# A change to a kernel

A Trainium2 kernel in Tile. Each change is traced through the code before it is run; then its result is given, and at the end why.

## The inputs

From the reference program:

~~~python
D_MODEL = 1024
BATCH = 1
SEQ = 512
DEPTH = 2
GRID_W = 64
CTX_LEN = 256
N_BRANCH = 3
N_MOD = 6
ATTN_HEADS = D_MODEL // 256
ATTN_HD = 64
ATTN_VD = 2 * ATTN_HD
ATTN_W = ATTN_HEADS * ATTN_VD
QBLOCK = 128
ROPE_BASE = 10000.0
ROPE_AXIS_DIM = ATTN_HD // 2
ROPE_FREQS = ROPE_AXIS_DIM // 2
LAMBDA_INIT_BASE = 0.8
LAMBDA_INIT_AMP = 0.6
LAMBDA_INIT_RATE = 0.3
POOL_WINDOWS = (2, 4, 8, 16)
POOL_GROUPS = len(POOL_WINDOWS)
POOL_W = D_MODEL // 2
POOL_GC = POOL_W // POOL_GROUPS
HYENA_W = D_MODEL // 2
HYENA_ORDER = 2
HYENA_SHORT = 3
HYENA_BANDS = 16
HYENA_EMB = 2 * HYENA_BANDS + 1
HYENA_FFN = 64
HYENA_FAST_DECAY = 0.3
HYENA_SLOW_DECAY = 1.5
HYENA_TARGET = 1e-2
FFN_HIDDEN = -(-(8 * D_MODEL) // (3 * 256)) * 256
Q0 = 0
K0 = Q0 + ATTN_W
V0 = K0 + ATTN_W
P0 = V0 + ATTN_W
H0 = P0 + POOL_W
G0 = H0 + (HYENA_ORDER + 1) * HYENA_W
IN_W = G0 + N_BRANCH * D_MODEL
EPS = 1e-6
kernel_name = 'hybrid_diffattn_pool_hyena_dit'
~~~

The reference program's inputs, by name, type and shape:

~~~text
x: float32 [1, 512, 1024]
c: float32 [1, 1024]
ctx: float32 [1, 256, 1024]
c_ctx: float32 [1024]
w_mod: float32 [2, 1024, 6144]
b_mod: float32 [2, 6144]
norm1_g: float32 [2, 1024]
norm2_g: float32 [2, 1024]
w_in: float32 [2, 1024, 6656]
lam_qk: float32 [2, 4, 64]
subln_g: float32 [2, 128]
w_attn_o: float32 [2, 512, 1024]
w_pool: float32 [2, 4, 128, 128]
pool_scale: float32 [2, 512]
w_pool_o: float32 [2, 512, 1024]
w_short: float32 [2, 3, 1536]
b_short: float32 [2, 1536]
hf_w1: float32 [2, 33, 64]
hf_b1: float32 [2, 64]
hf_freq1: float32 [2, 64]
hf_w2: float32 [2, 64, 64]
hf_b2: float32 [2, 64]
hf_freq2: float32 [2, 64]
hf_w3: float32 [2, 64, 2048]
hy_bias: float32 [2, 2, 512]
w_hy_o: float32 [2, 512, 1024]
w_out: float32 [2, 1024, 1024]
w_ffn_in: float32 [2, 1024, 5632]
w_ffn_out: float32 [2, 2816, 1024]
final_g: float32 [1024]
~~~

## The kernel

This version passes the check below. Parts that the changes do not touch are left out, as marked.

~~~python
import math
from contextlib import ExitStack
import numpy as np
import concourse.bass as bass
import concourse.tile as tile
from concourse import mybir
from concourse._compat import with_exitstack
F32 = mybir.dt.float32
F32R = mybir.dt.float32r
AF = mybir.ActivationFunctionType
ALU = mybir.AluOpType
AX = mybir.AxisListType
P = 128
D = 1024
L = 512
C = 256
T = L + C
KD = 8
FH = 22
HEADS = 4
EPS = 1e-6
WIN = (2, 4, 8, 16)
PADC = 8
MAGIC = 12582912.0
INV2PI = 0.15915494309189535
PI_LO = 3.1415925
# ... lines 27 to 30 left out
NCOL = 121
FFN_PARTS = ((6, 6, 5, 5), (8, 7, 7))
GF = (((1, 1, 0), (0, 1, 1)) * 3 + ((1, 1, 1), (1, 2, 2)), ((2, 1, 2), (2, 1, 2), (2, 1, 2), (2, 2, 2)))
GF0 = (2, 0)
def constants():
# ... lines 36 to 49 left out
    rope = np.zeros((P, 2, L), f)
# ... lines 51 to 53 left out
        rope[p, 0] = np.cos(a)
        rope[p, 1] = np.sin(a) * (-1.0 if (q % 32) < 16 else 1.0)
# ... lines 56 to 61 left out
    bands = np.linspace(1e-4, 15, 16, dtype=np.float64).astype(f)
    q0 = 0
    for n, base in ((L, 0), (C, L)):
        t01 = np.linspace(0.0, 1.0, n, dtype=np.float64).astype(f)
        tr = np.arange(n, dtype=f)
        an = (f(2.0 * math.pi) * tr)[:, None] * bands[None, :] / f(n)
        zz = np.concatenate([t01[:, None], np.cos(an), np.sin(an)], -1).astype(f)
        ex = np.exp(-t01[:, None] * deltas[None, :]).astype(f)
        nb = n // P
        z[:, 0, base:base + n] = zz.T
# ... lines 72 to 74 left out
        for m in range(-nb, nb):
            if m >= 0:
                v = ex[128 * m:128 * (m + 1)]
            else:
                t = 128 * (-m) - np.arange(P)
                v = np.where((t < n)[:, None], ex[np.minimum(t, n - 1)], 0.0)
            i = m + nb
            dec[q0 + i // 2, :, i % 2, :] = v
        q0 += nb
    c["zt"] = z
    c["dec"] = np.ascontiguousarray(dec.reshape(6, P, 2, 4, P).transpose(0, 3, 1, 2, 4))
# ... lines 86 to 108 left out
    def tiles(w, n):
        k, m = w.shape[1] // P, w.shape[2] // n
        return np.ascontiguousarray(w.reshape(-1, k, P, m, n).transpose(0, 3, 2, 1, 4)).reshape(-1, m, P, k * n)
# ... lines 112 to 122 left out
def build(ctx: ExitStack, tc: tile.TileContext, io: dict, out: bass.AP, dbg=None):
    nc = tc.nc
    V, A, PE, SP, G = nc.vector, nc.scalar, nc.tensor, nc.sync, nc.gpsimd
    cst = ctx.enter_context(tc.tile_pool(name="cst", bufs=1))
    sm = ctx.enter_context(tc.tile_pool(name="sm", bufs=4))
    wp = ctx.enter_context(tc.tile_pool(name="wp", bufs=2))
    keep = ctx.enter_context(tc.tile_pool(name="keep", bufs=1))
    dr = ctx.enter_context(tc.tile_pool(name="dr", bufs=1, space=bass.MemoryType.DRAM))
    uid = [0]
    def nm(s):
        uid[0] += 1
        return f"{s}{uid[0]}"
    ph = {}
    def phase(name, **tags):
        st = ExitStack()
        ph["pool"] = st.enter_context(tc.tile_pool(name=name, bufs=1, reuse_waits="tile"))
        ph["tags"] = tags
        return st
    def PT(tag, n, shape, dt=F32):
        size, cnt = ph["tags"][tag]
        assert int(np.prod(shape[1:])) * 4 <= size, (tag, n, shape)
        return ph["pool"].tile(shape, dt, tag=tag, name=nm(n), bufs=cnt)
    def TA(n, dt=F32R, shape=None):
        return keep.tile(shape or [P, T], dt, tag="a", name=nm(n), bufs=16)
    def TH(n, dt=F32):
        return keep.tile([P, T], dt, tag="h", name=nm(n), bufs=8)
    def TP(n, dt=F32, shape=None):
        return PT("p", n, shape or [P, min(ph["tags"]["p"][0] // 4, T)], dt)
    def TB(n, dt=F32, shape=None):
        return PT("b", n, shape or [P, 512], dt)
    def FB(tag, n, dt=F32, shape=None):
        return PT(tag if tag in ph["tags"] else "b", n, shape or [P, 512], dt)
    def SM(n, w, bufs=4):
        return sm.tile([P, w], F32, tag=f"sm{w}x{bufs}", name=nm(n), bufs=bufs)
    def CT(n, shape, dt=F32):
        return cst.tile(shape, dt, tag=n, name=n)
    ps = {}
    def open_psum(layer):
        st = ExitStack()
        ps["pool"] = st.enter_context(tc.tile_pool(name=f"ps{layer}", bufs=4, space=bass.MemoryType.PSUM))
        ps["layer"] = layer
        return st
    def PX(n="x"):
        return ps["pool"].tile([P, 512], F32, tag="x", name=nm(n), bufs=4)
    LAT, CTX = (0, L), (L, C)
    HALF = ((0, 256), (256, 256))
    class Acc:
        def __init__(self, rng):
            self.rng = rng
            if ps["layer"] == 0:
                t = ps["pool"].tile([P, 1024], F32, tag="d", name=nm("d"), bufs=2)
                self.aps = [t[:, c:c + n] for c, n in rng]
                end = rng[-1][0] + rng[-1][1]
                self.whole = [(t[:, rng[0][0]:end], rng[0][0], end - rng[0][0])]
            else:
                t = ps["pool"].tile([P, 512], F32, tag="d", name=nm("d"), bufs=4)
                self.aps = [t[:, c:c + n] if c < L else PX("dx")[:, 0:n] for c, n in rng]
                self.whole = [(a, c, n) for a, (c, n) in zip(self.aps, rng)]
        def segs(self):
            return [(a, c, n) for a, (c, n) in zip(self.aps, self.rng)]
        def pieces(self):
            return self.whole
    def split_to(hi, lo, src):
        A.copy(hi, src)
        V.tensor_tensor(out=lo, in0=src, in1=hi.bitcast(F32), op=ALU.subtract)
    ahead = [0]
    def units(src, K, mts, xs, rng, evict):
        per = 2 if K <= 4 else 1
        def step(m):
            n = K * per * P
            raw = wp.tile([P, 1024], F32, tag="wr", name=nm("wr"), bufs=3)
            SP.dma_start(out=raw[:, 0:n], in_=src(m))
            wh = wp.tile([P, 1024], F32R, tag="wh", name=nm("wh"), bufs=2)
            wl = wp.tile([P, 1024], F32R, tag="wl", name=nm("wl"), bufs=2)
# ... lines 197 to 199 left out
            for j in range(per):
                acc = Acc(rng)
                for k in range(K):
                    for pi, (w, xi) in enumerate(((wh, 0), (wh, 1), (wl, 0))):
                        c0 = (k * per + j) * P
                        for o, c, nn in acc.segs():
                            PE.matmul(o, w[:, c0:c0 + P], x[k][xi][:, c:c + nn],
                                      start=(k == 0 and pi == 0), stop=(k == K - 1 and pi == 2))
                evict(m + j, acc)
        return [lambda m=m: step(m) for m in mts]
    def rstd(src, n, inv_n, name):
        t = SM(name + "t", n)
        V.tensor_scalar(out=t[:], in0=src, scalar1=inv_n, scalar2=EPS, op0=ALU.mult, op1=ALU.add)
        s = SM(name + "s", n)
        A.activation(s[:], t[:], AF.Sqrt)
        r = SM(name + "r", n)
        V.reciprocal(r[:], s[:])
        q = SM(name + "q", n)
        V.tensor_tensor(out=q[:], in0=r[:], in1=r[:], op=ALU.mult)
        V.tensor_tensor(out=q[:], in0=q[:], in1=t[:], op=ALU.mult)
        V.tensor_scalar(out=q[:], in0=q[:], scalar1=-0.5, scalar2=1.5, op0=ALU.mult, op1=ALU.add)
        r2 = SM(name + "z", n)
        V.tensor_tensor(out=r2[:], in0=r[:], in1=q[:], op=ALU.mult)
        return r2
    def spread(r, j0, n):
        dg = TB("dg")
        for j in range(n):
            V.tensor_scalar(out=dg[:, j * P:(j + 1) * P], in0=ident[:], scalar1=r[:, j0 + j:j0 + j + 1],
                            scalar2=None, op0=ALU.mult)
        o = PX("sp")
        PE.matmul(o[:, 0:n * P], ones[:], dg[:, 0:n * P], start=True, stop=True)
        return o[:, 0:n * P]
    def sumsq_add(st, hk, c0, n):
        cs = slice(c0, c0 + n)
        if c0 not in st:
            st[c0] = keep.tile([P, L], F32, tag="ssq", name=nm("ssq"), bufs=2)
            A.activation(st[c0][:, 0:n], hk[:, cs], AF.Square)
        else:
            sq = TB("sq")
            A.activation(sq[:, 0:n], hk[:, cs], AF.Square)
            V.tensor_tensor(out=st[c0][:, 0:n], in0=st[c0][:, 0:n], in1=sq[:, 0:n], op=ALU.add)
    def stats(src, n):
        o = PX("st")
        for j in range(n):
            PE.matmul(o[:, j:j + 1], src[:, j * P:(j + 1) * P], ones[:, 0:1], start=True, stop=True)
        return o[:, 0:n]
    def norm_range(hs, st, rng, g, sh, a):
        c0, n = rng
        s = 0 if c0 < L else 1
        r = rstd(stats(st[c0], n // P), n // P, 1.0 / D, "n")
        b = spread(r, 0, n // P)
        cs = slice(c0, c0 + n)
        for k in range(KD):
            if len(a) <= k:
                a.append((TA("ah"), TA("al")))
            hi, lo = a[k]
            t = TB("nt")
            V.scalar_tensor_tensor(out=t[:, 0:n], in0=hs[k][:, cs], scalar=g[s][:, k:k + 1], in1=b,
                                   op0=ALU.mult, op1=ALU.mult)
            A.activation(hi[:, cs], t[:, 0:n], AF.Identity, bias=sh[s][:, k:k + 1])
            V.scalar_tensor_tensor(out=lo[:, cs], in0=t[:, 0:n], scalar=sh[s][:, k:k + 1],
                                   in1=hi[:, cs].bitcast(F32), op0=ALU.add, op1=ALU.subtract)
    cols = [CT(f"cols{l}", [P, NCOL]) for l in range(2)]
    mods = [CT(f"mod{l}", [P, 48, 2]) for l in range(2)]
    cact = CT("cact", [P, 8, 2])
    def first_norm(hs, more):
        o = PX("mo")
        ov = o[:, 0:16].rearrange("p (m v) -> p m v", v=2)
        acc = [[TB("ma") for _ in range(2)] for _ in range(2)]
        big = PT("kl", "xt", [P, 3, 1024])
        xt = [big[:, i] for i in range(3)] + [PT("u", "xt", [P, 1024])[:] for _ in range(2)]
        xt.append(PT("kc", "xt", [P, 1024])[:])
        ss = SM("ss", 24)
        sr = SM("sr", 6)
        for i in range(8):
            if i == 2:
                for j in range(6):
                    src = io["x"][0, j * P:(j + 1) * P] if j < 4 else io["ctx"][0, (j - 4) * P:(j - 3) * P]
                    SP.dma_start(out=xt[j], in_=src)
            hv = [TA("wm", F32, [P, 512]) for _ in range(2)]
            for h in range(2):
                SP.dma_start(out=hv[h][:], in_=io["w_mod_first"][0, 8 + i, :, h * 512:(h + 1) * 512])
            src = io["w_mod"][0][i * P:(i + 1) * P, 0:1024]
            if i < 7:
                t = PT("y", "wm", [P, 1024]) if i < 4 else wp.tile([P, 1024], F32, tag="wr", name=nm("wr"), bufs=3)
                SP.dma_start(out=t[:], in_=src)
                rows = [t[:, 0:512], t[:, 512:1024]]
            else:
                rows = [PT("mh", "wm", [P, 512])[:] for _ in range(2)]
                for h in range(2):
                    SP.dma_start(out=rows[h], in_=src[:, h * 512:(h + 1) * 512])
            for k in range(8):
                PE.matmul(ov[:, i, :], hv[k // 4][:, (k % 4) * P:(k % 4 + 1) * P], cact[:, k, :],
                          start=(k == 0), stop=(k == 7))
            for v in range(2):
                for h in range(2):
                    if i == 0:
                        V.tensor_scalar(out=acc[v][h][:], in0=rows[h], scalar1=cact[:, i, v:v + 1], scalar2=None,
                                        op0=ALU.mult)
                    else:
                        V.scalar_tensor_tensor(out=acc[v][h][:], in0=rows[h], scalar=cact[:, i, v:v + 1],
                                               in1=acc[v][h][:], op0=ALU.mult, op1=ALU.add)
            if i == 2:
                for j in range(6):
                    sq = ps["pool"].tile([P, 1024], F32, tag="d", name=nm("d"), bufs=2)
                    for q in range(4):
                        qs = slice(q * 256, q * 256 + 256)
                        A.activation(sq[:, qs], xt[j][:, qs], AF.Square, accum_out=ss[:, j * 4 + q:j * 4 + q + 1])
            if i == 2:
                V.tensor_reduce(out=sr[:], in_=ss[:].rearrange("p (j q) -> p j q", q=4), axis=AX.X, op=ALU.add)
                r = rstd(sr[:], 6, 1.0 / D, "n")
                for j in range(6):
                    V.tensor_scalar(out=xt[j], in0=xt[j], scalar1=r[:, j:j + 1], scalar2=None, op0=ALU.mult)
                for k in range(8):
                    tp = Acc([LAT, CTX])
                    for j in range(6):
                        ap, c0, _ = tp.segs()[j // 4]
                        PE.transpose(ap[:, j * P - c0:(j + 1) * P - c0], xt[j][:, k * P:(k + 1) * P], ident[:])
                    for ap, c0, n in tp.pieces():
                        A.copy(hs[k][:, c0:c0 + n], ap)
        for v in range(2):
            for m in range(8):
                PE.matmul(o[:, 16 + v * 8 + m:17 + v * 8 + m], acc[v][m // 4][:, (m % 4) * P:(m % 4 + 1) * P],
                          ones[:, 0:1], start=True, stop=True)
        for v in range(2):
            V.tensor_tensor(out=mods[0][:, 8:16, v], in0=ov[:, :, v], in1=cols[0][:, R_BM + 8:R_BM + 16],
# ... lines 326 to 330 left out
        for k in range(8):
            hi, lo = TA("ah"), TA("al")
            for s, (c0, n) in enumerate((LAT, CTX)):
# ... lines 334 to 337 left out
                V.tensor_tensor(out=lo[:, cs], in0=hs[k][:, cs], in1=hi[:, cs].bitcast(F32), op=ALU.subtract)
            a.append((hi, lo))
        return a
    def mod_steps(l, n, nv):
        for hf in range(2):
            acc = [FB("fl", "ma") for _ in range(nv)]
            for k in range(8):
# ... lines 345 to 347 left out
                for v in range(nv):
                    sc = cact[:, k, v:v + 1]
                    if k == 0:
                        V.tensor_scalar(out=acc[v][:], in0=raw[:], scalar1=sc, scalar2=None, op0=ALU.mult)
                    else:
                        V.scalar_tensor_tensor(out=acc[v][:], in0=raw[:], scalar=sc, in1=acc[v][:],
                                               op0=ALU.mult, op1=ALU.add)
                if k < 7:
                    yield False, nv
            o = PX("mo")
            for v in range(nv):
                for m in range(4):
                    PE.matmul(o[:, v * 4 + m:v * 4 + m + 1], acc[v][:, m * P:(m + 1) * P], ones[:, 0:1],
                              start=True, stop=True)
            m0 = n * 8 + hf * 4
            for v in range(nv):
                V.tensor_tensor(out=mods[l][:, m0:m0 + 4, v], in0=o[:, v * 4:v * 4 + 4],
                                in1=cols[l][:, R_BM + m0:R_BM + m0 + 4], op=ALU.add)
            yield True, nv
    background = []
    whole = [True]
    def step():
        while background:
            try:
                whole[0], cost = next(background[0])
                return cost
            except StopIteration:
                background.pop(0)
        return None
    def pump(n=1):
        while n > 0:
            c = step()
            if c is None:
                return
            n -= c
    def settle():
        while not whole[0]:
            step()
    def finish(n=0):
        while len(background) > n and step() is not None:
            pass
    def norm_cols(l, which, nv):
        sc = 1 if which == 0 else 4
        r = R_N1 if which == 0 else R_N2
        g, sh = [], []
        for v in range(nv):
            t = CT(nm(f"g{l}{which}{v}"), [P, 8])
            V.scalar_tensor_tensor(out=t[:], in0=mods[l][:, sc * 8:sc * 8 + 8, v], scalar=1.0,
                                   in1=cols[l][:, r:r + 8], op0=ALU.add, op1=ALU.mult)
            s = CT(nm(f"s{l}{which}{v}"), [P, 8])
            V.tensor_copy(s[:], mods[l][:, (sc - 1) * 8:sc * 8, v])
            g.append(t)
            sh.append(s)
        return g, sh
    HY0 = dict(fm=(3072, 4), mh=(3072, 2), b=(2048, 10), y=(4096, 4), w=(4096, 1), u=(6144, 2),
               kl=(14336, 1), kc=(6144, 1))
    HY1 = dict(fm=(2048, 4), b=(2048, 13), y=(4096, 4), u=(6144, 2), kl=(14336, 2))
    psum = open_psum(0)
    pst = phase("hyena0", **HY0)
    SP.dma_start(out=cact[:], in_=io["cc"])
    SP.dma_start(out=cols[0][:], in_=io["cols"][0])
    ident = CT("ident", [P, P])
    SP.dma_start(out=ident[:], in_=io["ident"])
    ones = CT("ones", [P, P])
    V.memset(ones[:], 1.0)
    A.activation(cact[:], cact[:], AF.Silu)
    dfth, dftl, idfth, idftl = (CT(n, [P, 2, P], F32R) for n in ("dfth", "dftl", "idfth", "idftl"))
    idft = CT("idft", [P, 2, P])
    sgn = CT("sgn", [P, 2])
    def transforms():
        dft = TB("dftraw")
        SP.dma_start(out=dft[:, 0:256], in_=io["dft"].rearrange("p r f -> p (r f)"))
        SP.dma_start(out=idft[:], in_=io["idft"])
        SP.dma_start(out=sgn[:], in_=io["sgn"])
        split_to(dfth[:].rearrange("p r f -> p (r f)"), dftl[:].rearrange("p r f -> p (r f)"), dft[:, 0:256])
        split_to(idfth[:], idftl[:], idft[:])
    def sin_of(dst, src, b, f):
        w = src.shape[1]
        x, t = FB("fx", "sx")[:, 0:w], FB("fx", "sn")[:, 0:w]
        V.tensor_scalar(out=x, in0=src, scalar1=b, scalar2=f, op0=ALU.add, op1=ALU.mult)
        V.tensor_scalar(out=t, in0=x, scalar1=INV2PI, scalar2=MAGIC, op0=ALU.mult, op1=ALU.add)
        V.tensor_scalar(out=t, in0=t, scalar1=-MAGIC, scalar2=None, op0=ALU.add)
        for cc in (C1, C2, C3):
            V.scalar_tensor_tensor(out=x, in0=t, scalar=-cc, in1=x, op0=ALU.mult, op1=ALU.add)
        V.tensor_scalar(out=x, in0=x, scalar1=PI_LO, scalar2=-PI_LO, op0=ALU.min, op1=ALU.max)
        A.activation(dst, x, AF.Sin)
    def mlp_steps(l, res):
        W = T if l == 0 else L
        rng = [LAT, CTX] if l == 0 else [LAT]
        z = [FB("fx", "z", F32, [P, W]) if l else PT("fm", "z", [P, W]) for _ in range(2)]
        for d in range(2):
            SP.dma_start(out=z[d][0:33, 0:W], in_=io["zt"][:, d, 0:W])
# ... lines 440 to 442 left out
        SP.dma_start(out=w12[64:128, 1, :], in_=io["hf_w2"][l])
        w3 = PT("w", "w3", [P, 2, 512])
        cl = cols[l]
        yield False, 0
        h = z
        for i in range(2):
            acc = [(PX("ml")[:, 0:n], c0, n) for c0, n in rng]
            for d in range(2):
                rs = slice(64 * d, 64 * d + 64)
                ks = rs if i else slice(0, 33)
                for o, c0, nn in acc:
                    PE.matmul(o[rs, :], w12[ks, i, :], h[d][ks, c0:c0 + nn], start=True, stop=True)
            hn = FB("fx", "fh", F32, [P, W]) if l else PT("fm", "fh", [P, W])
            for o, c0, nn in acc:
                sin_of(hn[:, c0:c0 + nn], o, cl[:, R_HF + 2 * i:R_HF + 1 + 2 * i],
                       cl[:, R_HF + 1 + 2 * i:R_HF + 2 + 2 * i])
            h = [hn, hn]
            if i == 0:
                for d in range(2):
                    SP.dma_start(out=w3[64 * d:64 * d + 64].rearrange("p o c -> p (o c)"),
                                 in_=io["hf_w3"][l][:, d * 1024:(d + 1) * 1024])
            yield False, 5
        hh, hl = PT("mh", "fhh", [P, W], F32R), PT("mh", "fhl", [P, W], F32R)
        res.append((hh, hl, w3))
        split_to(hh[:, 0:W], hl[:, 0:W], h[0][:, 0:W])
        yield False, 1
    def w3_cols(mlp, cg):
        w = FB("fl", "w3s", F32R, [P, 2, 2, P])
        src = mlp[2][:, :, cg * P:(cg + 1) * P]
        A.copy(w[:, 0], src)
        V.tensor_tensor(out=w[:, 1], in0=src, in1=w[:, 0].bitcast(F32), op=ALU.subtract)
        return w
    def filter_steps(l, mlp, cg, lat, rinv, seg_out):
        hh, hl, _ = mlp
        w3 = w3_cols(mlp, cg)
        nb = 4 if lat else 2
        base = 0 if lat else L
        q0 = 0 if lat else 4
        cc = slice(cg * P, cg * P + P)
        acc = FB("fl", "fa", shape=[P, 2, 2, P])
        af = acc[:].rearrange("p b o c -> p (b o c)")
        pairs = [-4, -2, 2, 0] if lat else [-2, 0]
        G = {}
        def seg(dl, cur, cb, pr, pb):
            K, done = seg_out(dl + nb - 1)
            for r in range(2):
                V.scalar_tensor_tensor(
                    out=K[:, :, r, :],
                    in0=cur[1 - r][:, cb * 256:cb * 256 + 256].rearrange("p (o c) -> p o c", o=2),
                    scalar=sgn[:, r:r + 1],
                    in1=pr[r][:, pb * 256:pb * 256 + 256].rearrange("p (o c) -> p o c", o=2),
                    op0=ALU.mult, op1=ALU.add)
            done()
# ... lines 496 to 553 left out
    def spectra(l, mlp, cg, lat):
        rinv = SM("rinv", 2, bufs=8)
        K = PT("kl" if lat else "kc", "K", [P, 7 if lat else 3, 2, 2, P])
        for _ in filter_steps(l, mlp, cg, lat, rinv[:], lambda i: (K[:, i], lambda: None)):
            pass
        return K, rinv
    rinv1 = CT("rinv1", [P, 4, 2])
    ksp = dr.tile([4, P, 7, 512], F32, name="ksp")
    def spectra_steps():
        res = []
        yield from mlp_steps(1, res)
        def place(cg, i):
            t = FB("fx", "K", F32, [P, 2, 2, P])
            return t, lambda: SP.dma_start(out=ksp[cg, :, i, :], in_=t[:].rearrange("p o r c -> p (o r c)"))
        for cg in range(4):
            yield from filter_steps(1, res[0], cg, True, rinv1[:, cg, :], lambda i, cg=cg: place(cg, i))
        yield True, 0
    def forward(vh, vl, nb):
        u = PT("u", "U", [P, 3, nb, P])
        w = nb * P
        for r in range(2):
            o = PX("ur")
            PE.matmul(o[:, 0:w], dfth[:, r, :], vh[:, 0:w], start=True, stop=False)
            PE.matmul(o[:, 0:w], dfth[:, r, :], vl[:, 0:w], start=False, stop=False)
            PE.matmul(o[:, 0:w], dftl[:, r, :], vh[:, 0:w], start=False, stop=True)
            A.copy(u[:, 1 + r].rearrange("p b c -> p (b c)"), o[:, 0:w])
            if r == 1:
                A.activation(u[:, 0].rearrange("p b c -> p (b c)"), o[:, 0:w], AF.Copy, scale=-1.0)
        return u
# ... lines 583 to 597 left out
    class Conv:
        def __init__(self, l, mlp, cg, lat):
            self.l, self.mlp, self.cg, self.lat = l, mlp, cg, lat
            self.nb = 4 if lat else 2
            self.w = self.nb * P
            self.base = 0 if lat else L
            self.ready = False
        def filt(self):
            if not self.ready:
                if self.l:
                    self.K, self.rinv = PT("kl", "K", [P, 7, 2, 2, P]), rinv1[:, self.cg, :]
                    SP.dma_start(out=self.K[:].rearrange("p i o r c -> p (i o r c)"),
                                 in_=ksp[self.cg].rearrange("p i f -> p (i f)"))
                else:
                    self.K, self.rinv = spectra(self.l, self.mlp[0], self.cg, self.lat)
                self.ready = True
        def start(self, v, x1, x2):
# ... lines 615 to 627 left out
            self.U = forward(vh, vl, nb)
        def first(self):
            self.y = spectral(self.K, 0, self.U, self.nb)
        def middle(self):
# ... lines 632 to 641 left out
            V.tensor_tensor(out=z[:, 0:w], in0=o[:, 0:w], in1=self.xt[:, 0:w], op=ALU.mult)
            zh, zl = TB("zh", F32R), TB("zl", F32R)
            split_to(zh[:, 0:w], zl[:, 0:w], z[:, 0:w])
            self.U = forward(zh, zl, nb)
        def second(self):
            nb, w = self.nb, self.w
            ds = slice(self.base, self.base + w)
            y = spectral(self.K, 1, self.U, nb)
            o = PX("yo")
            for i in range(nb):
                for r in range(2):
                    PE.matmul(o[:, i * P:(i + 1) * P], y[:, i, r, :], idft[:, r, :], start=(r == 0), stop=(r == 1))
            V.scalar_tensor_tensor(out=self.x2[:, ds], in0=o[:, 0:w], scalar=self.rinv[:, 1:2],
                                   in1=self.x2[:, ds], op0=ALU.mult, op1=ALU.mult)
    swap = list(range(16, 32)) + list(range(0, 16))
    def layer(l, a, hs, pst, prepare):
        last = l == 1
        cx = not last
        W = T if cx else L
        cl = cols[l]
        rng = [LAT, CTX] if cx else [LAT]
        cuts = [LAT, CTX] if cx else list(HALF)
        streams = [False, True] if cx else [True]
        win = lambda m: io["w_in"][l, m]
        mlp = []
        convs = [Conv(l, mlp, cg, lat) for cg in range(4) for lat in streams]
        if l:
            hsp = dr.tile([KD, P, T], F32, name=f"hsp{l}")
# ... lines 670 to 673 left out
        ysp = dr.tile([4, P, T], F32, name=f"ysp{l}")
        gsp = dr.tile([24, P, T], F32, name=f"gsp{l}")
        def gate(mt, acc):
            g = TP("gt") if "p" in ph["tags"] else TH("gt")
            for o, c0, nn in acc.pieces():
                A.activation(g[:, c0:c0 + nn], o, AF.Sigmoid)
            SP.dma_start(out=gsp[mt - 28, :, 0:W], in_=g[:, 0:W])
        gates = units(win, 8, range(28, 52), a, rng, gate)
        def fill(n):
            for _ in range(n):
                if gates:
                    gates.pop(0)()
        fm = {}
        def short(mt, acc):
            j = mt - 16
            y = TH("x2") if j >= 8 else PT("fm", "fm", [P, W])
            for o, c0, nn in acc.pieces():
                A.activation(y[:, c0:c0 + nn], o, AF.Identity, scale=cl[:, R_WS + 12 + j:R_WS + 13 + j],
                             bias=cl[:, R_BS + j:R_BS + j + 1])
            for tap, (a0, b0) in ((0, (1, 0)), (24, (0, 1))):
                for o, c0, nn in acc.segs():
                    V.scalar_tensor_tensor(out=y[:, c0 + a0:c0 + nn - b0], in0=o[:, b0:nn - a0],
                                           scalar=cl[:, R_WS + tap + j:R_WS + tap + j + 1],
                                           in1=y[:, c0 + a0:c0 + nn - b0], op0=ALU.mult, op1=ALU.add)
            fm[j] = y
        def hin(cg):
            for u in units(win, 8, [16 + cg, 20 + cg, 24 + cg], a, rng, short):
                u()
        hin(0)
        ahead[0] = 3000
        prepare(mlp)
        convs[0].filt()
        fill(GF0[l])
        convs[0].start(fm[0], fm[4], fm[8])
        for i, u in enumerate(convs):
            nxt = convs[i + 1] if i + 1 < len(convs) else None
            u.first()
            fill(GF[l][i][0])
            u.middle()
            if nxt:
                nxt.filt()
                if nxt.cg != u.cg:
                    hin(nxt.cg)
                nxt.start(fm[nxt.cg], fm[4 + nxt.cg], fm[8 + nxt.cg])
            fill(GF[l][i][1])
            u.second()
            if nxt is None or nxt.cg != u.cg:
                SP.dma_start(out=ysp[u.cg, :, 0:W], in_=u.x2[:, 0:W])
            fill(GF[l][i][2])
        pst.close()
        pst = phase(f"att{l}", qz=(4 * W, 4), kv=(4 * T, 8), aw=(4 * T, 4), pp=(4 * (W + 24), 5), at=(2048, 6),
                    b=(2048, 6 if cx else 11), rope=(2048, 2), pw=(512, 3))
        rope = [PT("rope", "rope", [P, L]) for _ in range(2)]
        for i in range(2):
            SP.dma_start(out=rope[i][:], in_=io["rope"][:, i, :])
        qkv = [{} for _ in range(HEADS)]
        qz = [[PT("qz", "qz", [P, W], F32R) for _ in range(2)] for _ in range(2)]
        for m in range(2):
            for t in qz[m]:
                G.memset(t[64 - 64 * m:128 - 64 * m, :].bitcast(F32), 0.0)
        def roped(mt, acc):
            segs = acc.segs()
            o = segs[0][0]
            sw, t1 = TB("sw"), TB("rt")
            V.stream_shuffle(out=sw[:], in_=o, mask=swap)
            V.tensor_tensor(out=sw[:], in0=sw[:], in1=rope[1][:], op=ALU.mult)
            V.tensor_tensor(out=t1[:], in0=o, in1=rope[0][:], op=ALU.mult)
            V.tensor_tensor(out=t1[:], in0=t1[:], in1=sw[:], op=ALU.add)
            src = [(t1, 0, L)] + ([(segs[1][0], L, C)] if len(segs) > 1 else [])
            if mt < 4:
                for t, c0, n in src:
                    for m in range(2):
                        rs = slice(64 * m, 64 * m + 64)
                        split_to(qz[m][0][rs, c0:c0 + n], qz[m][1][rs, c0:c0 + n], t[rs, 0:n])
            else:
                hi, lo = PT("kv", "kh", [P, T], F32R), PT("kv", "kl", [P, T], F32R)
                for t, c0, n in src:
                    split_to(hi[:, c0:c0 + n], lo[:, c0:c0 + n], t[:, 0:n])
                qkv[mt % 4]["k"] = (hi, lo)
        def vtok(mt, acc):
            hi, lo = PT("kv", "vth", [P, T], F32R), PT("kv", "vtl", [P, T], F32R)
            for v, c0, n in acc.segs():
                vf = TB("vf")
                A.copy(vf[:, 0:n], v)
                o = PX("vtp")
                for j in range(n // P):
                    PE.transpose(o[:, j * P:(j + 1) * P], vf[:, j * P:(j + 1) * P], ident[:])
                split_to(hi[:, c0:c0 + n], lo[:, c0:c0 + n], o[:, 0:n])
            qkv[mt % 4]["v"] = (hi, lo)
        def qkv_units(h):
            return (units(win, 8, [8 + h], a, [LAT, CTX], vtok) + units(win, 8, [4 + h], a, [LAT, CTX], roped)
                    + units(win, 8, [h], a, rng, roped))
        def weights(h, q0, lat):
            kh, kl = qkv[h]["k"]
            qs = slice(q0, q0 + P)
            sl = [PX("s"), PX("s")] if lat else None
            sct = PX("sc")
            scs = [sct[:, m * 256:m * 256 + 256] for m in range(2)]
            for m in range(2):
                qh, ql = qz[m]
                for pi, (x, y) in enumerate(((qh, kh), (qh, kl), (ql, kh))):
                    kw = dict(start=(pi == 0), stop=(pi == 2))
                    if lat:
                        PE.matmul(sl[m][:], x[:, qs], y[:, 0:L], **kw)
                    PE.matmul(scs[m], x[:, qs], y[:, L:T], **kw)
            mx = SM("mx", 8, bufs=6)
            V.tensor_reduce(out=mx[:, 0:2], in_=sct[:].rearrange("p (m k) -> p m k", m=2), axis=AX.X, op=ALU.max)
            if lat:
                for m in range(2):
                    V.tensor_reduce(out=mx[:, 2 + m:3 + m], in_=sl[m][:], axis=AX.X, op=ALU.max)
                V.tensor_tensor(out=mx[:, 0:2], in0=mx[:, 0:2], in1=mx[:, 2:4], op=ALU.max)
            V.tensor_scalar(out=mx[:, 4:6], in0=mx[:, 0:2], scalar1=-0.125, scalar2=None, op0=ALU.mult)
            su = SM("su", 8, bufs=6)
            ec = TB("ec")
            el = []
            for m in range(2):
                A.activation(ec[:, m * 256:m * 256 + 256], scs[m], AF.Exp, scale=0.125, bias=mx[:, 4 + m:5 + m],
                             accum_out=su[:, m:m + 1])
                if lat:
                    e = TB("el")
                    A.activation(e[:], sl[m][:], AF.Exp, scale=0.125, bias=mx[:, 4 + m:5 + m],
                                 accum_out=su[:, 2 + m:3 + m])
                    el.append(e)
            if lat:
                V.tensor_tensor(out=su[:, 0:2], in0=su[:, 0:2], in1=su[:, 2:4], op=ALU.add)
            V.reciprocal(su[:, 4:6], su[:, 0:2])
            V.tensor_tensor(out=su[:, 6:7], in0=su[:, 5:6], in1=nlam[:, l:l + 1], op=ALU.mult)
            aw = PT("aw", "aw", [P, T])
            for e0, e1, c0, nn in (([(el[0][:], el[1][:], 0, L)] if lat else [])
                                   + [(ec[:, 0:256], ec[:, 256:512], L, C)]):
                A.activation(aw[:, c0:c0 + nn], e0, AF.Copy, scale=su[:, 4:5])
                V.scalar_tensor_tensor(out=aw[:, c0:c0 + nn], in0=e1, scalar=su[:, 6:7],
                                       in1=aw[:, c0:c0 + nn], op0=ALU.mult, op1=ALU.add)
            return aw
        def values(h, aws, q0, ot):
            lat = q0 < L
            vh, vl = qkv[h]["v"]
            kts = list(range(6)) if lat else [4, 5]
            ats = []
            for kt in kts[::2]:
                o = PX("at")
                for j in range(2):
                    for i in range(2):
                        c = (j * 2 + i) * P
                        PE.transpose(o[:, c:c + P], aws[i][:, (kt + j) * P:(kt + j + 1) * P], ident[:])
                ah, al = PT("at", "ath", [P, 512], F32R), PT("at", "atl", [P, 512], F32R)
                split_to(ah[:], al[:], o[:])
                ats += [(ah, al, 0), (ah, al, 256)]
            o = PX("av")
            n = 0
            for kt, (ah, al, c) in zip(kts, ats):
                ks = slice(kt * P, (kt + 1) * P)
                for x, y in ((vh, ah), (vh, al), (vl, ah)):
                    PE.matmul(o[:, 0:256], x[:, ks], y[:, c:c + 256], start=(n == 0), stop=(n == 3 * len(kts) - 1))
                    n += 1
            A.copy(ot[:, q0:q0 + 256], o[:, 0:256])
        def sub_stats(ot):
            o = PX("st")
            for c0, n in rng:
                sq = TB("osq")
                A.activation(sq[:, 0:n], ot[:, c0:c0 + n], AF.Square)
                for j in range(n // P):
                    PE.matmul(o[:, c0 // P + j:c0 // P + j + 1], sq[:, j * P:(j + 1) * P], ones[:, 0:1],
                              start=True, stop=True)
            return rstd(o[:, 0:W // P], W // P, 1.0 / P, "o")
        def sub_norm(ot, r):
            for c0, n in rng:
                b = spread(r, c0 // P, n // P)
                cs = slice(c0, c0 + n)
                V.scalar_tensor_tensor(out=ot[:, cs], in0=ot[:, cs], scalar=subg[:, l:l + 1], in1=b,
                                       op0=ALU.mult, op1=ALU.mult)
        LP = PADC + L + PADC
        PB = LP + C + PADC
        mixed = []
        def pool(mt, acc):
            g = mt - 12
            u, n1, n2 = (PT("pp", "pu", [P, PB if cx else LP]) for _ in range(3))
            for c0, n in ((0, PADC), (PADC + L, PADC)) + (((LP + C, PADC),) if cx else ()):
                V.memset(u[:, c0:c0 + n], 0.0)
            places = [(PADC, 0, L)] + ([(LP, L, C)] if cx else [])
            for (o, c0, nn), (pc, _, _) in zip(acc.segs(), places):
                A.copy(u[:, pc:pc + nn], o)
            cur, lo, hi = u, 0, LP + C + PADC if cx else LP
            s = 1
            while s < WIN[g]:
                nx = n2 if cur is n1 else n1
                h0 = s // 2 if s > 1 else 1
# ... lines 861 to 868 left out
            for pc, c0, nn in places:
# ... lines 870 to 872 left out
                V.scalar_tensor_tensor(out=pt[:, c0:c0 + nn], in0=cur[:, pc:pc + nn], scalar=1.0 / WIN[g],
                                       in1=u[:, pc:pc + nn], op0=ALU.mult, op1=ALU.subtract)
            p_h, p_l = PT("pp", "ph", [P, W], F32R), PT("pp", "pq", [P, W], F32R)
            split_to(p_h[:, 0:W], p_l[:, 0:W], pt[:, 0:W])
            wt = PT("pw", "wpr", [P, P])
            SP.dma_start(out=wt[:], in_=io["w_pool"][l, g])
            wh, wl = PT("pw", "wph", [P, P], F32R), PT("pw", "wpl", [P, P], F32R)
            split_to(wh[:], wl[:], wt[:])
            ac = Acc(rng)
            for o, c0, nn in ac.segs():
                for pi, (x, y) in enumerate(((wh, p_h), (wh, p_l), (wl, p_h))):
                    PE.matmul(o, x[:], y[:, c0:c0 + nn], start=(pi == 0), stop=(pi == 2))
            mx = TH("mx")
            for o, c0, nn in ac.pieces():
                A.activation(mx[:, c0:c0 + nn], o, AF.Copy, scale=cl[:, R_PS + g:R_PS + g + 1])
            mixed.append(mx)
        oraw = []
        for u in qkv_units(0):
            u()
        left = []
        for h in range(HEADS):
            dense = units(win, 8, [12 + h], a, rng, pool)
            dense += qkv_units(h + 1) if h + 1 < HEADS else gates
            def fill(n=1):
                for _ in range(n):
                    if dense:
                        dense.pop(0)()
            def rest(n):
                while left and left[0][0] <= n:
                    left.pop(0)[1]()
            ot = TH("ot")
            oraw.append(ot)
            aws = [weights(h, i * P, True) for i in range(2)]
            fill()
            rest(0)
            aws += [weights(h, i * P, True) for i in range(2, 4)]
            fill()
            values(h, aws[0:2], 0, ot)
            rest(1)
            if cx:
                awc = [weights(h, L + i * P, False) for i in range(2)]
            fill(2)
            values(h, aws[2:4], 256, ot)
            rest(2)
            r = {}
            if cx:
                left.append((0, lambda h=h, awc=awc, ot=ot: values(h, awc, L, ot)))
            left.append((0, lambda ot=ot, r=r: r.update(r=sub_stats(ot))))
            left.append((1, lambda ot=ot, r=r: sub_norm(ot, r["r"])))
        fill(9)
        rest(9)
        settle()
        pst.close()
        pw = T if cx else L
        pst = phase(f"mrg{l}", p=(4 * pw, 26 if cx else 38), b=(2048, 6))
        def split_all(ts):
            res = []
            for t in ts:
                hi, lo = TP("sh", F32R), TP("sl", F32R)
                split_to(hi[:, 0:W], lo[:, 0:W], t[:, 0:W])
                res.append((hi, lo))
            return res
        mg = {}
        if cx:
            for n in (2, 3, 4):
                background.append(mod_steps(0, n, 2))
        def gated(i, acc):
            g = TP("gl")
            SP.dma_start(out=g[:, 0:W], in_=gsp[i, :, 0:W])
            for o, c0, nn in acc.pieces():
                V.tensor_tensor(out=g[:, c0:c0 + nn], in0=o, in1=g[:, c0:c0 + nn], op=ALU.mult)
            return g
        def ev_p(d, acc):
            mg[d] = gated(8 + d, acc)
        def ev_a(d, acc):
            g = gated(d, acc)
            V.tensor_tensor(out=mg[d][:, 0:W], in0=mg[d][:, 0:W], in1=g[:, 0:W], op=ALU.add)
        ms = {}
        def ev_y(d, acc):
            g = gated(16 + d, acc)
            V.tensor_tensor(out=g[:, 0:W], in0=mg[d][:, 0:W], in1=g[:, 0:W], op=ALU.add)
            hi, lo = TA("gh"), TA("gl2")
            split_to(hi[:, 0:W], lo[:, 0:W], g[:, 0:W])
            ms[d] = (hi, lo)
        def branch(name, ts, ev):
            xs = split_all(ts)
            for u in units(lambda m: io[name][l, m // 2], 4, range(0, 8, 2), xs, rng, ev):
                u()
                pump(2)
# ... lines 962 to 964 left out
        for j in range(4):
            t = TH("yl")
            SP.dma_start(out=t[:, 0:W], in_=ysp[j, :, 0:W])
            yl.append(t)
        branch("w_hy_o", yl, ev_y)
        if cx:
            finish(2)
            settle()
        pst.close()
        pst = (phase("ffn0", p=(4 * T, 15), b=(2048, 4), mh=(2048, 2), w=(4096, 1), fl=(2048, 3), fg=(2048, 6),
                     fx=(2048, 7)) if cx else phase("ffn1", p=(2048, 32), b=(2048, 12)))
        h2 = {}
        st2 = {}
        def ev_out(d, acc):
            for o, c0, nn in acc.segs():
                if d not in h2:
                    h2[d] = TH("h")
                    SP.dma_start(out=h2[d][:, 0:W], in_=hsp[d, :, 0:W])
                cs = slice(c0, c0 + nn)
                s = 0 if c0 < L else 1
                V.scalar_tensor_tensor(out=h2[d][:, cs], in0=o, scalar=mods[l][:, 16 + d, s:s + 1],
                                       in1=h2[d][:, cs], op0=ALU.mult, op1=ALU.add)
                sumsq_add(st2, h2[d], c0, nn)
        a = []
        nxt = []
        for r in cuts:
            for u in units(lambda m: io["w_out"][l, m], 8, range(8), [ms[d] for d in range(8)], [r], ev_out):
                u()
                pump(4)
# ... lines 994 to 997 left out
        hs = [h2[d] for d in range(8)]
        if cx:
            background.append(mod_steps(0, 5, 2))
            for n in range(6):
                background.append(mod_steps(1, n, 2 if n < 2 else 1))
            background.append(spectra_steps())
        f0 = 0
        st3 = {}
        sg, hid = {}, {}
        def ev_gate(f, acc):
            if f not in sg:
                sg[f] = TP("si")
            for o, c0, nn in acc.pieces():
                A.activation(sg[f][:, c0:c0 + nn], o, AF.Silu)
        def ev_up(mt, acc):
            f = mt - FH
            if f not in hid:
                hid[f] = (TP("hh", F32R), TP("hl", F32R))
            hi, lo = hid[f]
            for o, c0, nn in acc.pieces():
                cs = slice(c0, c0 + nn)
                V.tensor_tensor(out=sg[f][:, cs], in0=o, in1=sg[f][:, cs], op=ALU.mult)
                split_to(hi[:, cs], lo[:, cs], sg[f][:, cs])
        def ffn_in(f, r, n=3):
            wsrc = lambda m: io["w_ffn_in"][l, m]
            for u in units(wsrc, 8, [f], a, r, ev_gate) + units(wsrc, 8, [FH + f], a, r, ev_up):
                u()
                pump(n)
# ... lines 1026 to 1035 left out
            def ev_h(d, acc):
                for o, c0, nn in acc.segs():
                    cs = slice(c0, c0 + nn)
                    s = 0 if c0 < L else 1
                    V.scalar_tensor_tensor(out=hs[d][:, cs], in0=o, scalar=mods[l][:, 40 + d, s:s + 1],
                                           in1=hs[d][:, cs], op0=ALU.mult, op1=ALU.add)
                    if final:
                        sumsq_add(st3, hs[d], c0, nn)
# ... lines 1044 to 1056 left out
    gb = []
    def finish_out(hs, st, r):
        c0, n = r
        if not gb:
# ... lines 1061 to 1079 left out
    def first_filters(mlp):
        for _ in mlp0:
            pass
        mlp.extend(res)
# ... lines 1084 to 1109 left out
    hs, st, a1 = layer(0, a0, hs, pst, first_filters)
    psum.close()
    psum = open_psum(1)
    pst = phase("hyena1", **HY1)
# ... lines 1114 to 1117 left out
_OUT = (1, L, D)
def kernel(**inputs):
# ... lines 1120 to 1125 left out
    for n, a in data.items():
        arrays[f"in_{n}_dram"] = a
        io[n] = nc.dram_tensor(f"in_{n}_dram", a.shape, mybir.dt.from_np(a.dtype), kind="ExternalInput").ap()
    out = nc.dram_tensor("out_0_dram", _OUT, F32, kind="ExternalOutput").ap()
# ... lines 1130 to 1134 left out
~~~

## The check

Each version is built for the chip and then run in the instruction-level simulator with its race detector on. The run must end, and the outputs must be finite and agree with the reference within bounds. A version can fail by a data race, a semaphore race, a deadlock, NaN or inf, wrong values, a read of memory that it has not written, or a refusal by the build. The simulator fills memory that was never written with NaN and refuses most reads of bytes that still belong to an earlier tile. Tile gives a tile its slot at its first write; tiles of one tag take their slots in the order in which the code first writes them, while other ready work may be reordered; a deadlock over slots is found when the kernel is built.

## Change 1, to the kernel above

~~~diff
--- before.py
+++ after.py
@@ -137,6 +137,8 @@
         st = ExitStack()
         ph["pool"] = st.enter_context(tc.tile_pool(name=name, bufs=1, reuse_waits="tile"))
         ph["tags"] = tags
+        for t, (size, cnt) in tags.items():
+            ph["pool"].tile([P, size // 4], F32, tag=t, name=nm("first"), bufs=cnt)
         return st
     def PT(tag, n, shape, dt=F32):
         size, cnt = ph["tags"][tag]
@@ -272,7 +274,7 @@
         ss = SM("ss", 24)
         sr = SM("sr", 6)
         for i in range(8):
-            if i == 2:
+            if i == 0:
                 for j in range(6):
                     src = io["x"][0, j * P:(j + 1) * P] if j < 4 else io["ctx"][0, (j - 4) * P:(j - 3) * P]
                     SP.dma_start(out=xt[j], in_=src)
@@ -299,13 +301,13 @@
                     else:
                         V.scalar_tensor_tensor(out=acc[v][h][:], in0=rows[h], scalar=cact[:, i, v:v + 1],
                                                in1=acc[v][h][:], op0=ALU.mult, op1=ALU.add)
-            if i == 2:
+            if i == 0:
                 for j in range(6):
                     sq = ps["pool"].tile([P, 1024], F32, tag="d", name=nm("d"), bufs=2)
                     for q in range(4):
                         qs = slice(q * 256, q * 256 + 256)
                         A.activation(sq[:, qs], xt[j][:, qs], AF.Square, accum_out=ss[:, j * 4 + q:j * 4 + q + 1])
-            if i == 2:
+            if i == 0:
                 V.tensor_reduce(out=sr[:], in_=ss[:].rearrange("p (j q) -> p j q", q=4), axis=AX.X, op=ALU.add)
                 r = rstd(sr[:], 6, 1.0 / D, "n")
                 for j in range(6):
@@ -399,9 +401,9 @@
             g.append(t)
             sh.append(s)
         return g, sh
-    HY0 = dict(fm=(3072, 4), mh=(3072, 2), b=(2048, 10), y=(4096, 4), w=(4096, 1), u=(6144, 2),
-               kl=(14336, 1), kc=(6144, 1))
-    HY1 = dict(fm=(2048, 4), b=(2048, 13), y=(4096, 4), u=(6144, 2), kl=(14336, 2))
+    HY0 = dict(kc=(6144, 1), mh=(3072, 2), w=(4096, 1), fm=(3072, 4), kl=(14336, 1), u=(6144, 2), b=(2048, 10),
+               y=(4096, 4))
+    HY1 = dict(fm=(2048, 4), kl=(14336, 2), u=(6144, 2), b=(2048, 13), y=(4096, 4))
     psum = open_psum(0)
     pst = phase("hyena0", **HY0)
     SP.dma_start(out=cact[:], in_=io["cc"])
@@ -721,8 +723,8 @@
                 SP.dma_start(out=ysp[u.cg, :, 0:W], in_=u.x2[:, 0:W])
             fill(GF[l][i][2])
         pst.close()
-        pst = phase(f"att{l}", qz=(4 * W, 4), kv=(4 * T, 8), aw=(4 * T, 4), pp=(4 * (W + 24), 5), at=(2048, 6),
-                    b=(2048, 6 if cx else 11), rope=(2048, 2), pw=(512, 3))
+        pst = phase(f"att{l}", rope=(2048, 2), bv=(2048, 3), kv=(4 * T, 8), qz=(4 * W, 4), pw=(512, 3),
+                    b=(2048, 3 if cx else 7), aw=(4 * T, 4), pp=(4 * (W + 24), 5), at=(2048, 6))
         rope = [PT("rope", "rope", [P, L]) for _ in range(2)]
         for i in range(2):
             SP.dma_start(out=rope[i][:], in_=io["rope"][:, i, :])
@@ -734,7 +736,7 @@
         def roped(mt, acc):
             segs = acc.segs()
             o = segs[0][0]
-            sw, t1 = TB("sw"), TB("rt")
+            sw, t1 = (PT("bv", "rt", [P, L]) for _ in range(2))
             V.stream_shuffle(out=sw[:], in_=o, mask=swap)
             V.tensor_tensor(out=sw[:], in0=sw[:], in1=rope[1][:], op=ALU.mult)
             V.tensor_tensor(out=t1[:], in0=o, in1=rope[0][:], op=ALU.mult)
@@ -753,7 +755,7 @@
         def vtok(mt, acc):
             hi, lo = PT("kv", "vth", [P, T], F32R), PT("kv", "vtl", [P, T], F32R)
             for v, c0, n in acc.segs():
-                vf = TB("vf")
+                vf = PT("bv", "vf", [P, L])
                 A.copy(vf[:, 0:n], v)
                 o = PX("vtp")
                 for j in range(n // P):
@@ -805,9 +807,7 @@
                 V.scalar_tensor_tensor(out=aw[:, c0:c0 + nn], in0=e1, scalar=su[:, 6:7],
                                        in1=aw[:, c0:c0 + nn], op0=ALU.mult, op1=ALU.add)
             return aw
-        def values(h, aws, q0, ot):
-            lat = q0 < L
-            vh, vl = qkv[h]["v"]
+        def turn(aws, lat):
             kts = list(range(6)) if lat else [4, 5]
             ats = []
             for kt in kts[::2]:
@@ -819,6 +819,10 @@
                 ah, al = PT("at", "ath", [P, 512], F32R), PT("at", "atl", [P, 512], F32R)
                 split_to(ah[:], al[:], o[:])
                 ats += [(ah, al, 0), (ah, al, 256)]
+            return ats
+        def values(h, ats, q0, ot):
+            kts = list(range(6)) if q0 < L else [4, 5]
+            vh, vl = qkv[h]["v"]
             o = PX("av")
             n = 0
             for kt, (ah, al, c) in zip(kts, ats):
@@ -828,10 +832,15 @@
                     n += 1
             A.copy(ot[:, q0:q0 + 256], o[:, 0:256])
         def sub_stats(ot):
-            o = PX("st")
+            sqs = []
             for c0, n in rng:
                 sq = TB("osq")
                 A.activation(sq[:, 0:n], ot[:, c0:c0 + n], AF.Square)
+                sqs.append((sq, c0, n))
+            return sqs
+        def sub_rstd(sqs):
+            o = PX("st")
+            for sq, c0, n in sqs:
                 for j in range(n // P):
                     PE.matmul(o[:, c0 // P + j:c0 // P + j + 1], sq[:, j * P:(j + 1) * P], ones[:, 0:1],
                               start=True, stop=True)
@@ -897,30 +906,40 @@
                 for _ in range(n):
                     if dense:
                         dense.pop(0)()
-            def rest(n):
-                while left and left[0][0] <= n:
-                    left.pop(0)[1]()
+            def rest():
+                if left:
+                    left.pop(0)()
             ot = TH("ot")
             oraw.append(ot)
+            m = {}
             aws = [weights(h, i * P, True) for i in range(2)]
+            rest()
             fill()
-            rest(0)
+            rest()
             aws += [weights(h, i * P, True) for i in range(2, 4)]
+            m["a"] = turn(aws[0:2], True)
             fill()
-            values(h, aws[0:2], 0, ot)
-            rest(1)
-            if cx:
-                awc = [weights(h, L + i * P, False) for i in range(2)]
-            fill(2)
-            values(h, aws[2:4], 256, ot)
-            rest(2)
-            r = {}
-            if cx:
-                left.append((0, lambda h=h, awc=awc, ot=ot: values(h, awc, L, ot)))
-            left.append((0, lambda ot=ot, r=r: r.update(r=sub_stats(ot))))
-            left.append((1, lambda ot=ot, r=r: sub_norm(ot, r["r"])))
-        fill(9)
-        rest(9)
+            rest()
+            values(h, m["a"], 0, ot)
+            awc = [weights(h, L + i * P, False) for i in range(2)] if cx else None
+            fill()
+            m["b"] = turn(aws[2:4], True)
+            rest()
+            fill()
+            values(h, m["b"], 256, ot)
+            def tail_turn(m=m, awc=awc):
+                if awc:
+                    m["c"] = turn(awc, False)
+            def tail_values(h=h, m=m, ot=ot):
+                if "c" in m:
+                    values(h, m["c"], L, ot)
+                m["sq"] = sub_stats(ot)
+            def tail_rstd(m=m):
+                m["r"] = sub_rstd(m["sq"])
+            left += [tail_turn, tail_values, tail_rstd, lambda m=m, ot=ot: sub_norm(ot, m["r"])]
+        while left or dense:
+            rest()
+            fill()
         settle()
         pst.close()
         pw = T if cx else L
~~~

### Trace

1. The diff, in order.
- `phase`: calls `tile()` once per tag, under the name "first", and writes nothing.
- `first_norm`: the x/ctx loads, the squares, `rstd`, the scaling and the transposes into `hs` move from i == 2 to i == 0. They touch `kl`, `u`, `kc`, PSUM tag `d`, `ss` and `sr`.
- HY0 and HY1: the same tags and sizes in a new order.
- `att`: tags reordered. New tag `bv` (2048, 3); `b` goes from 6 to 3 in layer 0 and from 11 to 7 in layer 1.
- `roped` and `vtok`: scratch moves from `b` to `bv`.
- `values` splits into `turn` (PSUM `x`, tag `at`) and `values`.
- `sub_stats` splits into the squares (tag `b`) and `sub_rstd` (PSUM `x`).
- Head loop: `rest()` now pops one closure per call, and `left` holds four closures per head.

2. `phase`. The added tiles have no writer and no reader. A tile takes its slot at its first write, so these hold none, and each shape `size // 4` in fp32 fits its tag. The printed lines show no fault here.

3. `first_norm` at i == 0. Are the operands written in time? The six loads into `xt` are issued at i == 0, before the squares. `ss[:, j * 4 + q]` covers columns 0 to 23, and `sr` reduces these to 6. `ident` is loaded before the phase work. PSUM: `o` holds one `x` bank, `sq` and `tp` use the two `d` slots, and each is read out by ScalarE. The open column group in `o` is finished for i == 0 (k from 0 to 7) before the transposes, which go to `d` banks, so no other start clears it. The Trainium skill's PSUM page states that a `first_mm` clears bits only in its own 2 KiB bank and quadrants. This closes.

4. Space. HY0 and HY1 keep their sums. `att0` has 3 + 3 slots of 2048 B where it had 6, an equal sum. `att1` has 3 + 7 = 10 where it had 11, so it shrinks.

5. `bv`. `roped` writes two tiles and `vtok` one per segment, two in all. The last reader of each is `split_to` or a transpose inside the same unit. Three slots suffice.

6. Slots of `kv`, `qz`, `at` and `aw` under the new loop.
- `kv` (8): head h and head h-1 can hold 8 tiles. Head h-1's `v` is last read in `tail_values`, emitted before head h's second fill, which runs `vtok` for h+1. This closes.
- `qz`: the next q unit is the fourth fill, after `awc`'s scores have read `qz`. Tracked dependencies order the rewrite.
- `at` (6): `turn(aws[0:2])` takes 6, `values(h, m["a"], ...)` frees them, then `turn(aws[2:4])` takes 6. `tail_turn` takes 2 and `tail_values` frees them before the next head's `turn`. This closes.
- `aw` (4): `awc`'s 2 are written after `turn` has read `aws[0:2]`. In the next head the first two weights join `awc`'s 2, and `tail_turn` frees those before weights 2 and 3. This closes.

7. Tag `b` in layer 0, three slots. Users now: `ec`, `el`, `el` in each latent `weights`; `ec` in each context one; two `osq` tiles per head; `dg` in `spread`. A latent `weights` call alone holds exactly three, because `ec` and both `el` are read only by the `aw` lines after all the exps. Head 0: `left` is empty, so every `rest()` does nothing, and consecutive calls recycle the three slots. At its end `left` holds four closures.

8. Head 1. First trips: weights 0 and 1 use and release `b`; `rest()` runs `tail_turn`; `fill()` runs the pool unit; `rest()` runs `tail_values`. That calls `sub_stats`: `sq = TB("osq")` for LAT and for CTX, then `sqs.append((sq, c0, n))`. Both tiles stay live until `PE.matmul(o[:, c0 // P + j:...], sq[...], ...)` in `sub_rstd`. That closure is popped only at the third `rest()`, after weights 2 and 3, `turn(aws[0:2])` and a fill.

9. Does weights 2 get its three slots? In code order the first writes of `b` are osq, osq, ec, el(0), el(1). The osq tiles take two slots and `ec` takes the third. `e = TB("el")` for m = 0 must wait for a release. `ec` cannot release, since its last readers are the `aw` lines, and these take their scales from `su`, which needs the `accum_out` of both `el` exps. So `el(0)` waits for an osq, hence for the matmuls of `sub_rstd`.

10. Can those matmuls be moved ahead, as ready work? They write `o = PX("st")`, tag `x` with 4 slots, first written in code order. Ahead of it stand s, s, sc of weights 2, s, s, sc of weights 3, and three `at` tiles from `turn`. Count: weights 2 takes three slots and weights 3's first s takes the fourth. The sc of weights 2 is released after its max and both `ec` exps, which are not blocked, so weights 3's second s takes that slot. Weights 3's sc then needs a slot.
- Weights 2's two s tiles are held until the `el` exps read them, and those exps wait on `b`.
- Weights 3's two s tiles are held until that call's own `el` exps, later still in `b`'s order.
So sc of weights 3 never gets a slot, and neither does `st`.

11. The cycle: `el(0)` of weights 2 waits for osq's slot; osq waits for the `sub_rstd` matmuls; those wait for an `x` slot behind sc of weights 3; that waits for weights 2's s, whose reader is the `el` exp. Could reordering open it? Only work not bound by the order of first writes moves, and every link here is a slot order or a data dependency. `sub_rstd` reads both osq tiles, so neither can be released earlier.

12. Remaining places, briefly. In layer 1 `rng` has one range, so there is one osq, and `b` has 7 slots: one osq plus three for `weights` fit. The final `while left or dense` drains everything. Data order of the split is sound: `m["a"]`, `m["b"]`, `m["c"]`, `m["sq"]` and `m["r"]` are each set before they are read, with default arguments binding each head's objects.

13. Forecast. The data paths close; the one fault is the slot cycle in layer 0, head 1, where two osq tiles in a three-slot `b` straddle two `weights` calls that each need three. It holds on every schedule that keeps first writes of a tag in code order, and is met when the kernel is built, before any output exists. Deadlock is expected.

Verdict before the run: it deadlocks (chance of passing: 4 in 100).

### Result

The version deadlocked.

~~~text
DeadlockException: Deadlock detected!
Tile el1011_5343 (needed by I-5344, InstActivation from kernel.py::796) is waiting for a slot of tag 'b' of pool 'att0' (bufs=3); all of that tag's slots are held by ec1010_5341, osq1003_5315, osq1004_5317.
Tile s1015_5357 (needed by I-5365, InstMatmult from kernel.py::779) is waiting for a slot of tag 'x' of pool 'ps0' (bufs=4); all of that tag's slots are held by s1005_5319, s1006_5320, s1014_5356, sc1016_5358.
Tile wph1240_6565 (needed by I-6567, InstTensorCopy from kernel.py::188) is waiting for a slot of tag 'pw' of pool 'att0' (bufs=3); all of that tag's slots are held by wph1119_5929, wpl1120_5930, wpr1239_6563.
Tile rt1064_5626 (needed by I-5629, InstTensorTensor from kernel.py::742) is waiting for a slot of tag 'bv' of pool 'att0' (bufs=3); all of that tag's slots are held by rt1063_5625, vf1038_5477, vf1040_5486.
Tile d1112_5857 (needed by I-5858, InstMatmult from kernel.py::208) is waiting for a slot of tag 'd' of pool 'ps0' (bufs=2); all of that tag's slots are held by d1062_5576, d1083_5684.
Tile wh1181_6207 (needed by I-6209, InstTensorCopy from kernel.py::188) is waiting for a slot of tag 'wh' of pool 'wp' (bufs=2); all of that tag's slots are held by wh1110_5853, wh1154_6057.
Tile wr1274_6691 (needed by I-6692, InstDMACopy from kernel.py::196) is waiting for a slot of tag 'wr' of pool 'wp' (bufs=3); all of that tag's slots are held by wr1180_6205, wr1201_6313, wr1230_6486.
If the tiles on a line above must be live at the same time, raise bufs= for their tag or give some of them another tag.
  line 1149, in kernel: with tile.TileContext(nc) as tc:
~~~

## Trying a fix

Steps 8 to 11 found it: tag `b` of `att0` is held by ec1010, osq1003 and osq1004 while el1011 waits, and s1015 waits on tag `x`. The two `osq` tiles need a home outside `b`; `bv` has room in that stretch at no extra space.

~~~diff
--- before.py
+++ after.py
@@ -835,5 +835,5 @@
             sqs = []
             for c0, n in rng:
-                sq = TB("osq")
+                sq = PT("bv", "osq", [P, L])
                 A.activation(sq[:, 0:n], ot[:, c0:c0 + n], AF.Square)
                 sqs.append((sq, c0, n))
~~~

Latent `weights` calls then have all three `b` slots. The risk moves to `bv`: between `sub_stats` and `sub_rstd` only the `vtok` unit runs, whose `vf` tiles can share the third slot, one after another. The two-tile `roped` units come after `sub_rstd` has released both `osq`. Space totals stay the same, and layer 1 holds one `osq`. A second fault hidden in layer 1 or a later phase remains possible, but none is visible. Chance of passing: 87 in 100.

The patched version passed the check.

The pass confirms that moving both `osq` tiles from `b` to `bv` opens the cycle; the patched version was not run on a chip. It cures the fault. Not quite true is "only the `vtok` unit runs": two `weights` calls and a `turn` run too, and head 3 has no `vtok`. Given up is slack in `bv`: both `vf` tiles share one slot. Squaring inside `sub_rstd` would be another place, untested, at the cost of the split.

## Why change 1 failed

The rule comes from the check text: tiles of one tag are first written in code order, and a slot cycle is found when the kernel is built. Two `osq` plus the three of a latent `weights` call make five, against `3 if cx`, so `el1011` must wait until an `osq` tile is released. That release cannot come first: the `sub_rstd` matmuls write `st`, whose first write stands behind that of `s1015` in tag `x`. `s1015` finds all four slots held, two of them by `s1005` and `s1006` of weights 2, whose `el` exps are the blocked work.

In the first kernel `b` had six slots in layer 0, and `sub_stats` ran its matmuls within the same call.

On a chip. The build stops while the instructions are being ordered, so no program exists and nothing reaches a chip.

The trace in hindsight. The forecast was right. Steps 8 and 9 decided it.

Step 10's "weights 3's second s takes that slot" and "sc of weights 3 never gets a slot" are false, as is the claim that weights 3's two s tiles are held, and step 11 repeats the second. The loop writes `sl[0]`, then `scs[0]`, then `sl[1]`: `sc1016` holds a slot and `s1015` waits. Step 10's list ending in "three `at` tiles" omits two `vtp` tiles from the second fill's `vtok`.

Step 5's "last reader of each is `split_to` or a transpose" fails for `sw`, last read by the add into `t1`. Step 3's "each is read out by ScalarE" fails for `sq`: ScalarE writes it, only `accum_out` is used later, and nothing reads the tile.

The patched version passed with the other edits of change 1 in place, so none of them makes the check fail.

To carry over. When a change splits a helper so that its scratch tiles stay live across other calls, add those tiles to what the calls between hold in the same tag. If the sum exceeds the slots, ask whether the last reads of those tiles can run before the blocked work; it is a deadlock when they stand behind that work through data or slot order. Follow PSUM slots in the order of first writes, not of `tile()` calls.
